# A change to a kernel

A Trainium2 kernel in raw Bass. Each change is traced through the code before it is run; then its result is given, and at the end why.

## The inputs

From the reference program:

~~~python
D_MODEL = 1024
BATCH = 1
SEQ = 1024
DEPTH = 1
DEC_BATCH = 8
DEC_SEQ = 1
PAST_LEN = 8192
PAGE_SIZE = 128
D_MIX = D_MODEL
D_HGRN = D_MIX // 2
D_S5 = D_MIX - D_HGRN
HGRN_HEAD_DIM = 128
HGRN_HEADS = D_HGRN // HGRN_HEAD_DIM
HGRN_CHUNK = 64
S5_GROUP_CH = 16
S5_GROUPS = D_S5 // S5_GROUP_CH
S5_STATE = 64
D_FF = ((8 * D_MODEL // 3 + 127) // 128) * 128
CONV_W = 3
D_IN_PROJ = 4 * D_HGRN + D_S5
ALPHA = (2 * DEPTH) ** 0.25
BETA = (8 * DEPTH) ** -0.25
LN_EPS = 1e-5
RMS_EPS = 1e-6
F_FLOOR = 1e-20
kernel_name = "hymba_hgrn2_s5_convffn_deepnorm_step"
~~~

The reference program's inputs, by name, type and shape:

~~~text
x_prompt: float32 [1, 1024, 1024]
x_sample: float32 [8, 1, 1024]
state_hgrn: float32 [1, 8, 4, 128, 128]
state_s5_re: float32 [1, 8, 32, 64]
state_s5_im: float32 [1, 8, 32, 64]
cache_ffn_conv: float32 [1, 8, 2, 5632]
w_in: float32 [1, 1024, 2560]
hgrn_lb_logits: float32 [1, 512]
hgrn_norm_g: float32 [1, 128]
s5_lambda_re: float32 [1, 32, 64]
s5_lambda_im: float32 [1, 32, 64]
s5_log_dt: float32 [1, 32]
s5_b_re: float32 [1, 32, 64, 16]
s5_b_im: float32 [1, 32, 64, 16]
s5_c_re: float32 [1, 32, 16, 64]
s5_c_im: float32 [1, 32, 16, 64]
s5_d: float32 [1, 512]
w_glu: float32 [1, 512, 512]
w_out: float32 [1, 1024, 1024]
ln1_g: float32 [1, 1024]
ln1_b: float32 [1, 1024]
w_ffn_up: float32 [1, 1024, 5632]
ffn_conv_w: float32 [1, 3, 5632]
ffn_conv_b: float32 [1, 5632]
w_ffn_down: float32 [1, 2816, 1024]
ln2_g: float32 [1, 1024]
ln2_b: float32 [1, 1024]
~~~

## The kernel

This version passes the check below. Parts that the changes do not touch are left out, as marked.

~~~python
import concourse.bass as bass
from concourse import mybir
from contextlib import ExitStack
F32 = mybir.dt.float32
F32R = mybir.dt.float32r
ALU = mybir.AluOpType
ACT = mybir.ActivationFunctionType
P = 128
D = 1024
KD = D // P
TP = 1024
NS = 8
# ... lines 13 to 16 left out
CH = 128
NC = TP // CH
# ... lines 19 to 22 left out
PR = GC // 2
# ... lines 24 to 83 left out
def order():
# ... lines 85 to 180 left out
    values = iter([NC, *range(NC)])
# ... lines 182 to 302 left out
    before, user = {}, {}
# ... lines 304 to 330 left out
def layer(nc, xT, w_units, w_v, w_glu, w_out, w_up, w_dn, s5q, s5p, dskip, lbl, normg, lnp, convp, s0, cache_old,
          yT, hp, s5st, cache_new, hs, cache_row0):
    ctx = ExitStack()
    with ctx:
        def sb(name, shape, dt=F32, c=ctx):
            return c.enter_context(nc.sbuf_tensor(name, shape, dt))
        def sem(name):
            return ctx.enter_context(nc.semaphore(name))
# ... lines 339 to 351 left out
        psum = ctx.enter_context(nc.psum_tensor("psum", [P, 8, 512], F32))
        ph1 = ExitStack()
        masks = sb("masks", [P, ACT_LEVEL, SB], mybir.dt.int8, ph1)
        V, Vs = sb("V", [P, NC, 512], F32, ph1), sb("Vs", [P, P], F32, ph1)
# ... lines 356 to 370 left out
        KS = sb("KS", [P, 2, P], F32, pa)
# ... lines 372 to 375 left out
        dk = sb("dk", [P, HEADS, 2], F32, pa)
        eye16 = sb("eye16", [P, 16], F32, pa)
# ... lines 378 to 384 left out
        def head(i):
            return {"FZ": sb(f"FZ{i}", [P, T], F32, pb), "Q": sb(f"Q{i}", [P, T], F32, pb),
                    "SG": sb(f"SG{i}", [P, T], F32, pb), "K": sb(f"K{i}", [P, T], F32, pb),
                    "QP": sb(f"QP{i}", [P, TP], F32, pb), "DP": sb(f"DP{i}", [P, TP], F32, pb),
                    "SC": sb(f"SC{i}", [P, NC, CH], F32, pb)}
        even = head(0)
        odd = {x: sb(f"{x}1", [P, NC, CH] if x == "SC" else [P, TP if x in ("QP", "DP") else T], F32, pb)
# ... lines 392 to 394 left out
        KT = KTQ[:, 0:TP].rearrange("p (c n) -> p c n", c=NC)
        DG = sb("DG", [P, NC, SB], F32, pb)
        S_all = sb("S_all", [P, NC + 1, P], F32, pb)
# ... lines 398 to 445 left out
        small_in, consts, dconsts, lbd, lbe = sems("small_in consts dconsts lbd lbe")
# ... lines 447 to 453 left out
        p_dt, p_e, p_ang, p_sin, wb_ready, ca_ready, k_ready = sems("p_dt p_e p_ang p_sin wb_ready ca_ready k_ready")
# ... lines 455 to 482 left out
        def banks(slot):
            return psum[:, 3 * slot:3 * slot + 3, 0:CW]
        v_all = V[:, :, :].rearrange("p c n -> p (c n)")
        xb = [x[:, 0:T] for x in st] + [v_all[:, T * i:T * i + T] for i in range(X_BUFS - 3)]
        half_w = slice(0, KD * P // 2), slice(KD * P // 2, KD * P)
# ... lines 488 to 503 left out
        def block_of(j):
            return slice(SB * j, SB * j + SB)
        def keys(l):
            return SB - LEVELS[l - 1] if l > 1 else SB
        def blk(b):
            return slice(CW * b, CW * b + CW)
# ... lines 510 to 541 left out
        def quarter(b):
            return slice(QW * b, QW * b + QW)
# ... lines 544 to 557 left out
                return TH[:, 2 * p + ("T3", "T2").index(x[:2]), :, :]
            return rows({"T1": XH, "T4": XL}[x[:2]], 0, 2 * p + 1)
        def gated(buf, k):
            if k < NK:
                return {"H": AH, "L": AL}[buf][:, k, :]
            return {"H": XH, "L": XL}[buf][:, k - NK, :]
        held_row = JT - 2
        def a_row(j):
            return RS[:, :] if j == held_row else hb[0][:, :]
        def static_source(n):
            if n < GLU_N:
                return w_units[n], KD * P
            if n < OUT_N:
                return w_glu[n - GLU_N], HEADS * P
            return w_out[n - OUT_N], KD * P
        def stored(i, n):
            return st_out[i], 16 * len([m for m in range(min(n, DIRECT[0])) if m % 3 == i])
        @block.sync
        def _(sp):
            def load_weights(n, slot, src, width):
                if not isinstance(n, int) or n >= 2:
                    sp.wait_ge(lo_done, n - 1)
                sp.dma_start(raw[slot][:, 0:width], src).then_inc(loaded[slot], 16)
            def load_x(k):
                if k >= X_BUFS:
                    sp.wait_ge(x_lo, k - X_BUFS + 1)
                sp.dma_start(xb[k % X_BUFS], xT[k]).then_inc(row_in[k], 16)
            def store_unit(n):
                sp.wait_ge(*evacuated(n))
                dst = uscr[n] if n < F_N else fscr[n - F_N]
                sp.dma_start(dst, st[n % 3][:, 0:T]).then_inc(st_out[n % 3], 16)
            def load_u(c):
                sp.wait_ge(st_out[c % 3], 16 * (c // 3 + 1))
                if c == 0:
                    sp.wait_ge(consts, 1)
                else:
                    sp.wait_ge(*filled(("s5_y", c - 1, 3)))
                v = uscr[c].rearrange("(g j) n -> j g n", j=16)
                for s in range(L):
                    sp.dma_start(U[16 * s:16 * s + 16, :, NS:NS + NL], v[:, :, NL * (7 - s):NL * (8 - s)]).then_inc(u_in, 16)
                sp.dma_start(U[16 * 7:16 * 8, :, 0:NS], v[:, :, TP:T]).then_inc(u_in, 16)
                sp.dma_start(U[0:16, :, NS + NL:UC], v[:, :, TP:T]).then_inc(u_in, 16)
            load_x(0)
            sp.dma_start(raw[0][:, half_w[0]], w_units[0][:, half_w[0]]).then_inc(w0_in, 16)
            sp.dma_start(lam[:, :, :].rearrange("p f n -> p (f n)"), s5q).then_inc(lam_in, 16)
            load_x(1)
            sp.dma_start(raw[0][:, half_w[1]], w_units[0][:, half_w[1]]).then_inc(loaded[0], 16)
            load_x(2)
            load_weights(1, 1, w_units[1], KD * P)
            for k in range(3, X_BUFS):
# ... lines 608 to 613 stand in the diff
                sp.dma_start(prm[c][:, :], s5p[c]).then_inc(prm_in[c], 16)
            for k in range(X_BUFS, KD):
                load_x(k)
            load_weights(2, 0, w_units[2], KD * P)
            sp.wait_ge(x_lo, X_BUFS)
            for k in range(KD):
                if k == X_BUFS:
                    sp.wait_ge(x_lo, KD)
                sp.dma_start(V[:, k, :], w_v[k]).then_inc(row_in[k], 16)
            sp.dma_start(XS[:, :, :], xT[:, :, TP:T].rearrange("k p n -> p k n")).then_inc(xs_in, 16)
            sp.dma_start(cache_row0, cache_old[:, 1, :]).then_inc(row0_out, 16)
            for step in ORDER:
                kind, c = step[0], step[1]
                if kind == "unit":
                    if c < DIRECT[0]:
                        store_unit(c)
                    if c + 3 < FFN_N:
                        src, width = static_source(c + 3)
                        load_weights(c + 3, (c + 3) % 2, src, width)
                elif kind == "s5_prep" and 0 < c < HEADS - 1:
                    sp.wait_ge(s5_full, c)
                    sp.dma_start(prm[(c + 1) % 2][:, :], s5p[c + 1]).then_inc(prm_in[(c + 1) % 2], 16)
                elif kind == "s5_k":
                    load_u(c)
                elif kind == "s5_d" and step[2] == 0:
                    sp.wait_ge(k_ready, 2 * (c + 1))
                    if c:
                        sp.wait_ge(*filled(("s5_y", c - 1, 3)))
                    for s in range(L):
                        for r in range(PR):
                            sp.dma_start(TM[16 * (7 - s):16 * (8 - s), 2 * r:2 * r + 2, 16 * s:P],
                                         KS[32 * r:32 * r + 16, :, 0:P - 16 * s]).then_inc(t_in, 16)
                elif kind == "s5_y" and step[2] == 2:
                    sp.wait_ge(s5_full, c + 1)
                    sp.dma_start(s5st[c], s5o[:, :, :, :]).then_inc(s5_out, 16)
                    sp.wait_ge(*freed(("s5_y", c, 3)))
                    sp.wait_ge(*freed(("s5_y", c, 2)))
                    sp.dma_start(yscr[c], Ysb[:, :, :].rearrange("p g n -> p (g n)")).then_inc(ys_out, 16)
                elif kind == "hp_load":
                    if c == 0:
                        sp.wait_ge(*filled(("values", NC - 1, "")))
                    elif c >= 2:
                        sp.wait_ge(*filled(("o", c - 2, "s")))
                    for i, dst in enumerate((FZ, Q)):
                        n = unit_of(i, c)
                        if n not in DIRECT:
                            sp.wait_ge(*stored(n % 3, n + 1))
                            sp.dma_start(dst[c % 2][:, :], fscr[n - F_N]).then_inc(fq_in[c % 2], 16)
                    if c:
                        n = unit_of(2, c - 1)
# ... lines 664 to 667 left out
                elif kind == "values" and c == NC:
                    sp.wait_ge(*freed((kind, c, "")))
                    for j in range(4):
                        sp.dma_start(vscr[:, P * j:P * j + P], Vs[32 * j:32 * j + NS, :]).then_inc(vs_out, 16)
# ... lines 672 to 684 left out
                elif kind == "save":
# ... lines 686 to 688 left out
                    sp.dma_start(hp[c], S_all[:, NC, :]).then_inc(hp_saved, 16)
# ... lines 690 to 827 left out
        def _(act):
# ... lines 829 to 832 left out
            def split_hi(n, count, slot, width):
# ... lines 834 to 836 left out
                me(act.activation(wh[slot][:, 0:width], raw[slot][:, 0:width], ACT.Copy), hi_done)
            def out_hi(m):
                act.wait_ge(stage_in[m - 2], 16)
                act.wait_ge(*freed(("kv", HEADS - 1, 1)))
                me(act.activation(WOH[m - 2][:, :], WOR[m - 2][:, :], ACT.Copy), wo_hi)
            for k in range(KD):
                act.wait_ge(row_in[k], 16)
                me(act.activation(XH[:, k, :], xb[k % X_BUFS], ACT.Copy), x_hi)
                if k == 0:
                    act.wait_ge(w0_in, 16)
                    me(act.activation(wh[0][:, half_w[0]], raw[0][:, half_w[0]], ACT.Copy), w0_hi)
                if k == 1:
                    act.wait_ge(loaded[0], 16)
                    me(act.activation(wh[0][:, half_w[1]], raw[0][:, half_w[1]], ACT.Copy), hi_done)
                if k == 2:
                    split_hi(1, 1, 1, KD * P)
            act.wait_ge(lbd, 1)
            me(act.activation(lbt[:, 1, :], lbt[:, 1, :], ACT.Exp), lbe)
            def use(name):
                b, k = USES[name]
                act.wait_ge(fill[b], k + 1)
                return psum[:, 6 + b, :], (free[b], k + 1)
            for step in ORDER:
                kind, c = step[0], step[1]
                if kind == "unit":
                    s, h = c % 2, c // 2
                    act_unit = c < OUT_N
                    if act_unit:
                        act.wait_ge(mm_done, c + 1)
                    if c < GLU_N:
                        if c in DIRECT:
                            if c == DIRECT[0]:
                                act.wait_ge(*filled(("o", 1, "s")))
                            else:
                                act.wait_ge(o_full, NB * 2)
                            dst = (Q, SG)[c - DIRECT[0]][1][:, :]
                        else:
                            if c >= 3:
                                act.wait_ge(st_out[c % 3], 16 * (c // 3))
                            else:
                                act.wait_ge(x_lo, KD)
                            dst = st[c % 3][:, 0:T]
                        if c < F_N:
                            for b in range(NB):
                                nn = min(CW, TP - b * CW) // L
                                me(act.activation(dst[:, 0:TP].rearrange("p (t n) -> p n t", t=L)[:, 43 * b:43 * b + nn, :],
                                                  psum[:, 3 * s + b, 0:nn * L].rearrange("p (n t) -> p n t", t=L), ACT.Copy))
                            me(act.activation(dst[:, TP:T], psum[:, 3 * s + 2, CW - NS:CW], ACT.Copy), evacuated(c))
                        elif c == DIRECT[1]:
                            me(act.activation(b3(dst), banks(s), ACT.Sigmoid), evacuated(c))
                            held["exp_and_ln"] = False
                        else:
                            me(act.activation(b3(dst), banks(s), ACT.Copy), evacuated(c))
                    elif c < OUT_N:
                        m = c - GLU_N
                        if m:
                            act.wait_ge(z_ready, m)
                        else:
                            act.wait_ge(g_lo, HEADS)
                        me(act.activation(b3(zb[m]), banks(s), ACT.Sigmoid), evacuated(c))
                        held["exp_and_ln"] = False
                    if act_unit:
                        split_hi(c + 2, h + 2, s, static_source(c + 2)[1])
                elif kind == "out_hi":
                    out_hi(c)
                elif kind == "zh":
                    act.wait_ge(z_ready, c + 1)
# ... lines 904 to 915 stand in the diff
                        me(act.activation(BT[i][:, :, :], ps.rearrange("p (r n) -> p r n", r=PR), ACT.Copy), fr)
                elif kind == "s5_y":
                    if c and step[2] == 0:
                        act.wait_ge(ys_out, 16 * c)
                    for q in (step[2], step[2] + 1):
                        ps, fr = use((kind, c, q))
                        gs = Y_GROUPS[q]
                        me(act.activation(Ysb[:, gs[0]:gs[-1] + 1:2, :], ps[:, 0:len(gs) * (NS + NL)].rearrange(
                            "p (g n) -> p g n", n=NS + NL), ACT.Gelu), fr)
                elif kind == "hp_sig":
                    act.wait_ge(fq_in[c % 2], (32, 32, 64, 48)[c])
                    if c == HEADS - 1:
                        act.wait_ge(*evacuated(DIRECT[0]))
                    fz = FZ[c % 2]
                    held["exp_and_ln"] = False
                    me(act.activation(K[c % 2][:, :], fz[:, :], ACT.Sigmoid, scale=-1.0))
                    me.sync()
                    me(act.activation(fz[:, :], fz[:, :], ACT.Sigmoid), sig_done)
                    if c:
                        act.wait_ge(sg_in, 16 * c)
                        g = SG[(c - 1) % 2]
                        me(act.activation(g[:, :], g[:, :], ACT.Sigmoid), sg_done)
                elif kind == "s0_scale":
                    act.wait_ge(s0_in, 16 * (c + 1))
                    act.wait_ge(qp_ready, c + 1)
                    for b in range(NS):
                        me(act.activation(S0[:, b, :], S0[:, b, :], ACT.Copy, scale=FZ[c % 2][:, TP + b:TP + b + 1]),
                           sf_ready if b == NS - 1 else None)
                elif kind == "level" and step[2] >= ACT_LEVEL:
                    l = step[2]
                    hh = LEVELS[l - 1]
                    ps, fr = use(step)
                    act.wait_ge(lv_ready, len(LEVELS) * c + l)
                    sc = SC[c % 2]
                    if l == ACT_LEVEL:
                        act.wait_ge(*freed(("level", c, ACT_LEVEL - 1)))
                        for j in range(CH // SB):
                            k = block_of(j)
                            me(act.activation(sc[k, :, k], DG[k, :, :], ACT.Copy), dg_used if j == CH // SB - 1 else None)
                    x = ps[:, 0:NC * hh].rearrange("p (c x) -> p c x", x=hh)
                    for k in range(0, CH, 2 * hh):
                        me(act.activation(sc[k:k + hh, :, k + hh:k + 2 * hh], x[k:k + hh], ACT.Copy), fr if k + 2 * hh == CH else None)
                elif kind == "kt":
                    if c:
                        act.wait_ge(o_full, NB * c)
                    for b in range(2):
                        ps, fr = use((kind, c, b))
                        me(act.activation(KT[:, 4 * b:4 * b + 4, :], ps.rearrange("p (c n) -> p c n", c=4), ACT.Copy), fr)
                elif kind == "o":
                    if c:
                        act.wait_ge(o_out, 16 * c)
                    for b in range(2):
                        ps, fr = use((kind, c, b))
                        me(act.activation(O[:, 512 * b:512 * b + 512], ps, ACT.Copy), fr)
                    ps, fr = use((kind, c, "s"))
                    me(act.activation(O[:, TP:T], ps[:, 0:NS], ACT.Copy), fr)
# ... lines 972 to 976 left out
                elif kind == "ms":
# ... lines 978 to 981 left out
                    ps, fr = use(step)
                    me(act.activation(KTQ[:, blk(b)], ps[:, 0:CW], ACT.Ln, bias=eps_rms[:, :]), fr)
                    me.sync()
                    me(act.activation(KTQ[:, blk(b)], KTQ[:, blk(b)], ACT.Exp, scale=-0.5), rms_e)
                elif kind == "gelu":
# ... lines 987 to 989 left out
                    me(act.activation(XH[:, c, 0:TP].rearrange("p (n t) -> p n t", t=L), ys[c][:, NS:NS + NL, :], ACT.Copy))
                    me(act.activation(XH[:, c, TP:T], ys[c][:, 0:NS, 0], ACT.Copy), g_hi)
                elif kind == "mix":
                    act.wait_ge(mm_done, OUT_N)
                    if c < HEADS - 1:
                        act.wait_ge(oa_in[c], 16)
                        me(act.activation(XH[:, c, :], zb[c], ACT.Copy), m_hi)
                    else:
                        b = step[2]
                        act.wait_ge(o_full, NB * c + b + 1)
                        me(act.activation(XH[:, c, blk(b)], O[:, blk(b)], ACT.Copy), m_hi)
                elif kind == "wv":
                    for k in range(KD):
                        act.wait_ge(row_in[k], 32)
                        me(act.activation(WVH[:, k, :], V[:, k, :], ACT.Copy), wv_hi)
# ... lines 1005 to 1015 left out
            def hi(w):
# ... lines 1017 to 1036 left out
                act.activation(dst, src, ACT.Copy).then_inc(w_hi, 1)
            def layer_norm1():
# ... lines 1039 to 1041 left out
                for b in range(NB):
# ... lines 1043 to 1055 left out
                    me(act.activation(hb[0][:, blk(b)], psum[:, 7, 0:CW], ACT.Ln, bias=eps_ln[:, :]))
                    me.sync()
                    me(act.activation(hb[0][:, blk(b)], hb[0][:, blk(b)], ACT.Exp, scale=-0.5), rstd1)
                    for m in range(KD):
# ... lines 1060 to 1063 left out
                        me(act.activation(XH[:, m, blk(b)], r, ACT.Copy), x1_hi)
            layer_norm1()
            def evacuate_tile(j, s):
# ... lines 1067 to 1076 left out
                act.activation(b3(ub[s][:, 2:2 + T]), banks(s), ACT.Copy).then_inc(u_full, 1)
                act.activation(b3(hb[s][:, :]), banks(s), ACT.Identity, scale=cp[s][:, 2:3], bias=cp[s][:, 3:4]).then_inc(h_full[s], 1)
            def take(j, name, group, s, b, bank):
                act.wait_ge(group_done, group_count(j, group))
                act.wait_ge(conv_done, 2 * (j - 1) + s + 1)
                act.activation(ubq(s, b), psum[:, bank, 0:QW], ACT.Copy).then_inc(piece, 1)
# ... lines 1083 to 1095 left out
            def gated_hi(j):
# ... lines 1097 to 1100 left out
                act.activation(gated("H", j - PARTS[q][0]), a_row(j), ACT.Copy).then_inc(a_hi, 1)
            def high(x):
# ... lines 1103 to 1105 left out
                act.activation(t_high(x), t_sums(x), ACT.Copy).then_inc(t_hi, 1)
            for s in range(2):
                evacuate_tile(0, s)
            for (kind, j), before, nxt in zip(STAGES[1:], STAGES, STAGES[2:] + [None]):
# ... lines 1110 to 1192 left out
                else:
                    act.wait_ge(group_done, group_count(JT - 1, GROUPS[-1][0]))
                    gated_hi(held_row)
                    for m in range(2, KD):
# ... lines 1197 to 1201 left out
                        act.activation(XH[:, m, 0:n], raw[m % 2][:, 0:n], ACT.Copy).then_inc(w_hi, 1)
# ... lines 1203 to 1215 left out
            def inverse(b):
                act.wait_ge(var2, b + 1)
                me(act.activation(hb[0][:, blk(b)], psum[:, 7, 0:CW], ACT.Ln, bias=eps_ln[:, :]))
# ... lines 1219 to 1334 left out
        def _(pe):
            def product(slot, k, xh, xl, b, first, last):
                w_h, w_l = wh[slot][:, k * P:(k + 1) * P], wl[slot][:, k * P:(k + 1) * P]
                for p_, (w, x) in enumerate(((w_h, xh), (w_h, xl), (w_l, xh))):
                    ins = nc.tensor.matmul(psum[:, 3 * slot + b, 0:CW], w, x[:, k, blk(b)],
                                           start=(first and p_ == 0), stop=(last and p_ == 2))
                return ins
            def products(slot, k, xh, xl, first, last, needs=((), (), ())):
                w_h, w_l = wh[slot][:, k * P:(k + 1) * P], wl[slot][:, k * P:(k + 1) * P]
                for p_, (w, x) in enumerate(((w_h, xh), (w_h, xl), (w_l, xh))):
                    for event in needs[p_]:
                        pe.wait_ge(*event)
                    for b in range(NB):
                        ins = nc.tensor.matmul(psum[:, 3 * slot + b, 0:CW], w, x[:, k, CW * b:CW * b + CW],
                                               start=(first and p_ == 0), stop=(last and p_ == 2))
                return ins
            class Use:
                def __init__(self, name):
# ... lines 1353 to 1355 left out
                    self.ps = psum[:, 6 + self.b, :]
                def done(self, ins):
                    ins.then_inc(fill[self.b], 1)
            def out_rows(i, rows):
                m, b = OUTS[i]
                for k in rows:
                    w_h, w_l = (w[m - 2][:, k * P:(k + 1) * P] for w in (WOH, WOL))
                    for p_, (w, x) in enumerate(((w_h, XH), (w_h, XL), (w_l, XH))):
                        last = nc.tensor.matmul(psum[:, out_bank(i), 0:CW], w, x[:, k, blk(b)],
# ... lines 1365 to 1369 left out
            for step in ORDER:
# ... lines 1371 to 1401 left out
                elif kind == "values":
                    cols = slice(c * P, c * P + P)
                    u = Use((kind, c, ""))
                    if c == NC:
                        pe.wait_ge(xs_in, 16)
                    for k in range(KD):
                        if c == NC:
                            pe.wait_ge(row_in[k], 32)
                            for j in range(4):
                                last = nc.tensor.matmul(u.ps[32 * j:32 * j + NS, 0:P], XS[:, k, :], V[:, k, P * j:P * j + P],
# ... lines 1412 to 1469 left out
                elif kind == "level":
# ... lines 1471 to 1479 left out
                    if l == 0:
                        for i in range(NC):
                            for j in range(CH // SB):
                                t = slice(i * CH + SB * j, i * CH + SB * j + SB)
                                last = nc.tensor.matmul(u.ps[block_of(j), i * SB:(i + 1) * SB], K[c % 2][:, t], Q[c % 2][:, t],
                                                        start=True, stop=True)
                    elif l == 1:
                        pairs = neighbours(c).rearrange("p (c j x) -> p c j x", j=CH // SB, x=SB // 2)
                        for j in range(CH // SB):
                            last = nc.tensor.matmul(u.ps[block_of(j), 0:NC * SB // 2].rearrange("p (c x) -> p c x", x=SB // 2),
                                                    ones_rms[:, 0:SB], pairs[:, :, j, :], start=True, stop=True)
                    elif l < ACT_LEVEL:
                        for i in range(NC):
# ... lines 1493 to 1496 left out
                    elif l < len(LEVELS):
                        hh = HB // 2
                        for i in range(NC):
# ... lines 1500 to 1503 left out
                    else:
                        for i in range(NC):
# ... lines 1506 to 1508 left out
                elif kind == "kt":
                    pe.wait_ge(lv_ready, len(LEVELS) * (c + 1))
                    for b in range(2):
                        u = Use((kind, c, b))
                        for i in range(4):
                            t = slice((4 * b + i) * CH, (4 * b + i + 1) * CH)
                            last = nc.tensor.transpose(u.ps[:, i * CH:(i + 1) * CH], K[c % 2][:, t], ident[:, :])
                        u.done(last)
                elif kind == "kv":
                    for b in range(2):
                        pe.wait_ge(*freed(("kt", c, b)))
                        u = Use((kind, c, b))
                        for i in range(4):
                            last = nc.tensor.matmul(u.ps[:, i * P:(i + 1) * P], KT[:, 4 * b + i, :],
                                                    V[:, 4 * b + i, c * P:(c + 1) * P], start=True, stop=True)
                        u.done(last)
                elif kind == "o":
                    pe.wait_ge(*freed(("level", c, len(LEVELS))))
                    for b in range(2):
                        pe.wait_ge(*freed(("kv", c, b)))
                        u = Use((kind, c, b))
                        for i in range(4):
                            k = 4 * b + i
                            o = u.ps[:, i * CH:(i + 1) * CH]
                            nc.tensor.matmul(o, V[:, k, c * P:(c + 1) * P], SC[c % 2][:, k, :], start=True, stop=False)
# ... lines 1534 to 1559 left out
            def mean_x1(b):
# ... lines 1561 to 1563 left out
                nc.tensor.matmul(psum[:, 6, 0:CW], ones_ln[:, :], hb[1][:, blk(b)], start=True, stop=False)
                pe.wait_ge(out_evac, 6 * (b + 1))
                nc.tensor.matmul(psum[:, 6, 0:CW], ones_ln[:, :], R[:, KD - 1, blk(b)], start=False, stop=True).then_inc(mean1, 1)
            def variance_x1(b):
# ... lines 1568 to 1570 left out
                nc.tensor.matmul(psum[:, 7, 0:CW], ones_ln[:, :], sqacc[:, 0, :], start=True, stop=False)
                pe.wait_ge(sq_high, 2 * (b + 1))
                nc.tensor.matmul(psum[:, 7, 0:CW], ones_ln[:, :], sqacc[:, 1, :], start=False, stop=True).then_inc(var1, 1)
# ... lines 1574 to 1605 left out
            def three(bank, w, k, xh, xl, start, stop, go_on=False):
                w_h, w_l = w
                for p_, (a, x) in enumerate(((w_h, xh), (w_h, xl), (w_l, xh))):
                    ins = nc.tensor.matmul(psum[:, bank, 0:CW], a[:, k * P:(k + 1) * P], x, start=(start and p_ == 0), stop=(stop and p_ == 2),
# ... lines 1610 to 1627 left out
            def quarters(bank, w, k, xh, xl, start, stop, go_on):
                w_h, w_l = w
                for p_, (a, x) in enumerate(((w_h, xh), (w_h, xl), (w_l, xh))):
                    ins = nc.tensor.matmul(psum[:, bank, 0:QW], a[:, k * P:(k + 1) * P], x, start=(start and p_ == 0), stop=(stop and p_ == 2),
# ... lines 1632 to 1700 left out
            def group(i, ks):
                m, b = LAST[i]
                bank = LAST_BANKS[i % HELD]
                for k in ks:
                    r = slice(k * P, (k + 1) * P)
                    w_h, w_l = (wh[m][:, r], wl[m][:, r]) if m < 2 else (XH[:, m, r], XL[:, m, r])
                    for p_, (w, x) in enumerate(((w_h, "H"), (w_h, "L"), (w_l, "H"))):
                        last = nc.tensor.matmul(psum[:, bank, 0:CW], w, gated(x, k)[:, blk(b)],
# ... lines 1709 to 1711 left out
            def mean(b):
# ... lines 1713 to 1715 left out
                nc.tensor.matmul(psum[:, 6, 0:CW], ones_ln[:, :], hb[1][:, blk(b)], start=True, stop=False)
                pe.wait_ge(*evacuated_last(KD - 1, b))
                nc.tensor.matmul(psum[:, 6, 0:CW], ones_ln[:, :], R[:, KD - 1, blk(b)], start=False, stop=True).then_inc(mean2, 1)
            def variance(b):
                pe.wait_ge(sq_used, 4 * (b + 1))
                if b:
                    pe.wait_ge(rstd2, b)
                nc.tensor.matmul(psum[:, 7, 0:CW], ones_ln[:, :], sqacc[:, 0, :], start=True, stop=False)
                pe.wait_ge(sq_high, 2 * (NB + b + 1))
                nc.tensor.matmul(psum[:, 7, 0:CW], ones_ln[:, :], sqacc[:, 1, :], start=False, stop=True).then_inc(var2, 1)
            for i in range(HELD):
                m, b = LAST[i]
                if b == 0:
                    pe.wait_ge(*low_done(("last", q, m)))
                if i == 0:
                    pe.wait_ge(a_lo, held_row)
                    pe.wait_ge(mix, mix_count(JT - 1, "C111"))
                if i == NB:
                    pe.wait_ge(mix, mix_count(JT - 1, "C211"))
                group(i, range(NK))
            for k in range(NK, nk):
                pe.wait_ge(a_lo, j0 + k + 1)
                for i in range(HELD):
                    group(i, [k])
            for i in range(HELD, len(LAST)):
                m, b = LAST[i]
                if b == 0:
                    pe.wait_ge(*low_done(("last", q, m)))
                pe.wait_ge(last_evac, i - HELD + 1)
                if (m, b) in ((2, 2), (5, 2)):
                    group(i, range(2))
                    (mean if m == 2 else variance)(1)
                    group(i, range(2, nk))
                else:
                    group(i, range(nk))
                if (m, b) == (3, 1):
                    mean(0)
                elif (m, b) == (6, 1):
                    variance(0)
            mean(NB - 1)
            pe.wait_ge(rstd2, NB - 1)
            for m in range(KD):
                pe.wait_ge(sq2, KD * (NB - 1) + m + 1)
                last = nc.tensor.matmul(psum[:, 7, 0:CW], ones_ln[:, :], square(KD * (NB - 1) + m), start=(m == 0), stop=(m == KD - 1))
            last.then_inc(var2, 1)
        @block.vector
        def _(dve):
            me = Lane(dve, dve_own)
            TT, TS, STT = dve.tensor_tensor, dve.tensor_scalar, dve.scalar_tensor_tensor
            def use(name):
                b, k = USES[name]
                dve.wait_ge(fill[b], k + 1)
                return psum[:, 6 + b, :], (free[b], k + 1)
# ... lines 1769 to 1774 stand in the diff
                me.sync()
            def S(i):
                return sm[:, i, :]
            def powers(A, top):
                m, n = 1, A.shape[2]
                while m < top:
                    w = min(m, top - m)
                    src = A[:, :, :, 1:1 + w]
                    f = [A[:, i, :, m:m + 1].unsqueeze(1).to_broadcast([P, 2, n, w]) for i in range(2)]
                    u_ = [x[:, 0:2 * n * w].rearrange("p (i r n) -> p i r n", i=2, r=n) for x in (ta5, tb5)]
                    me(TT(u_[0], src, f[0], ALU.mult))
                    do(TT(u_[1], src, f[1], ALU.mult))
                    me(TT(A[:, 0, :, m + 1:m + 1 + w], u_[0][:, 0], u_[1][:, 1], ALU.subtract))
                    do(TT(A[:, 1, :, m + 1:m + 1 + w], u_[0][:, 1], u_[1][:, 0], ALU.add))
                    m *= 2
            def s5_angle():
                dve.wait_ge(p_dt, 1)
                dve.wait_ge(lam_in, 16)
                do(TS(S(8), lam[:, 0, :], -1e-4, None, ALU.min))
                me(TT(S(9), lam[:, 1, :], S(0), ALU.mult))
                do(TT(S(1), S(8), S(0), ALU.mult), p_e)
                do(TS(S(10), S(9), INV_TWO_PI, ROUND, ALU.mult, ALU.add))
                do(TS(S(10), S(10), ROUND, None, ALU.subtract))
                do(STT(S(9), S(10), -TWO_PI_1, S(9), ALU.mult, ALU.add))
                do(STT(S(9), S(10), -TWO_PI_2, S(9), ALU.mult, ALU.add))
                do(STT(S(9), S(10), -TWO_PI_3, S(9), ALU.mult, ALU.add))
                me(TS(S(4), S(9), PI_SAFE, -PI_SAFE, ALU.min, ALU.max))
                do(TS(S(11), S(9), 1.5707963267948966, None, ALU.add))
                do(TS(S(12), S(11), 3.141592653589793, -6.283185307179586, ALU.is_gt, ALU.mult))
                do(TT(S(11), S(11), S(12), ALU.add))
                do(TS(S(5), S(11), PI_SAFE, -PI_SAFE, ALU.min, ALU.max), p_ang)
            def s5_param():
                dve.wait_ge(p_sin, 1)
                lim, sin, cos, mag = lam[:, 1, :], S(6), S(7), S(2)
                me(TT(PW[:, 0, :, 1], mag, cos, ALU.mult))
                me(TT(PW[:, 1, :, 1], mag, sin, ALU.mult))
                me(dve.memset(PW[:, 0, :, 0], 1.0))
                me(dve.memset(PW[:, 1, :, 0], 0.0))
                me(dve.memset(E[:, 0, :, 0], 1.0))
                me(dve.memset(E[:, 1, :, 0], 0.0))
                me(TT(S(14), S(8), S(8), ALU.mult))
                do(TT(S(15), lim, lim, ALU.mult))
                ar, ai = PW[:, 0, :, 1], PW[:, 1, :, 1]
                me(TS(S(13), ar, -1.0, None, ALU.add))
                do(TT(S(14), S(14), S(15), ALU.add))
                me(dve.reciprocal(S(14), S(14)))
                me(TT(S(15), S(13), S(8), ALU.mult))
                me(TT(S(16), ai, lim, ALU.mult))
                me(TT(S(17), ai, S(8), ALU.mult))
                do(TT(S(18), S(13), lim, ALU.mult))
                me(TT(S(15), S(15), S(16), ALU.add))
                do(TT(S(17), S(17), S(18), ALU.subtract))
                me(TT(S(5), S(17), S(14), ALU.mult))
                do(TT(S(4), S(15), S(14), ALU.mult))
                x, y = cos, sin
                for i in range(3):
# ... lines 1831 to 1833 left out
                    do(TT(S(27), x, y, ALU.mult))
                    me(TT(ox, S(25), S(26), ALU.subtract))
                    do(TS(oy, S(27), 2.0, None, ALU.mult))
# ... lines 1837 to 1840 left out
            for k in range(KD):
# ... lines 1842 to 1846 left out
                if 1 <= k <= 2:
                    dve.wait_ge(hi_done, k)
                    part = half_w[1] if k == 1 else slice(0, KD * P)
                    me(split(wl[k - 1][:, part], raw[k - 1][:, part], wh[k - 1][:, part]), lo_done)
            dve.wait_ge(small_in, 16 * (3 + PR))
            me(TT(lbt[:, 1, :], lbt[:, 0, :], lbt[:, 0, :], ALU.subtract), lbd)
            dve.wait_ge(lbe, 1)
            me(dve.reciprocal(lbt[:, 2, :], lbt[:, 1, :]))
            me.sync()
            me(TT(lbt[:, 2, :], lbt[:, 2, :], lbt[:, 1, :], ALU.mult))
            me.sync()
            me(TT(lb[:, :], lbt[:, 2, :], lbt[:, 2, :], ALU.subtract))
            me.sync()
            me(TS(oml[:, :], lb[:, :], -1.0, 1.0, ALU.mult, ALU.add))
            def s5_prep(c):
                p5, r4 = prm[c % 2], slice(PR * c, PR * c + PR)
                bre, bim, cre, cim = (p5[:, 64 * i:64 * i + 64].rearrange("p (r j) -> p r j", j=16) for i in range(4))
                PWv = PW[:, :, r4, :]
                dve.wait_ge(prm_in[c % 2], 16 * (c // 2 + 1))
                bc = lambda a: a[:, r4].unsqueeze(2).to_broadcast([P, PR, 16])
                t0, t1 = ([x[:, 64 * i:64 * i + 64].rearrange("p (r j) -> p r j", j=16) for i in range(2)] for x in (ta5, tb5))
                for i, (x, y) in enumerate(((bre, bim), (bim, bre))):
                    me(TT(t0[i], x, bc(S(4)), ALU.mult))
                    me(TT(t1[i], y, bc(S(5)), ALU.mult))
                me.sync()
                if c:
                    dve.wait_ge(*filled(("s5_y", c - 1, 3)))
                me(TT(bb[0][:, :, :], t0[0], t1[0], ALU.subtract))
                do(TT(bb[1][:, :, :], t0[1], t1[1], ALU.add))
                bt = lambda a: a.unsqueeze(3).to_broadcast([P, PR, L + 1, 16])
                bj = lambda a: a.unsqueeze(2).to_broadcast([P, PR, L + 1, 16])
                u0, u1 = (x[:, 0:PR * (L + 1) * 16].rearrange("p (r t j) -> p r t j", r=PR, t=L + 1) for x in (ta5, tb5))
                me(TT(u0, bj(cre), bt(PWv[:, 0]), ALU.mult))
                do(TT(u1, bj(cim), bt(PWv[:, 1]), ALU.mult))
                do(TT(CA[0][:, :, :, :], u0, u1, ALU.subtract))
                me(TT(u0, bj(cre), bt(PWv[:, 1]), ALU.mult))
                do(TT(u1, bj(cim), bt(PWv[:, 0]), ALU.mult))
                do(STT(CA[1][:, :, :, :].rearrange("p r t j -> p (r t j)"), ta5[:, 0:PR * (L + 1) * 16], -1.0,
                       tb5[:, 0:PR * (L + 1) * 16], ALU.mult, ALU.subtract), ca_ready)
                bt = lambda a: a.unsqueeze(3).to_broadcast([P, PR, L, 16])
                bj = lambda a: a.unsqueeze(2).to_broadcast([P, PR, L, 16])
                u0, u1 = (x[:, 0:PR * L * 16].rearrange("p (r t j) -> p r t j", r=PR, t=L) for x in (ta5, tb5))
                if c == 0:
                    dve.wait_ge(consts, 1)
                    do(TT(eye16[:, :], ident[:, 0:16], ident[:, 32:48], ALU.add))
                    do(TT(eye16[:, :], eye16[:, :], ident[:, 64:80], ALU.add))
                    do(TT(eye16[:, :], eye16[:, :], ident[:, 96:112], ALU.add))
                    for j in range(CH // SB):
                        me(dve.tensor_copy(masks[block_of(j), :, :], wide_masks[block_of(j), :, block_of(j)]))
                for i, op in ((0, ALU.subtract), (1, ALU.add)):
                    me(TT(u0, bj(bb[i][:, :, :]), bt(PWv[:, 0, :, 0:L]), ALU.mult))
                    do(TT(u1, bj(bb[1 - i][:, :, :]), bt(PWv[:, 1, :, 0:L]), ALU.mult))
                    do(TT(WB[i].rearrange("p r (t j) -> p r t j", j=16), u0, u1, op), wb_ready if i else None)
            def s5_k(c):
                for q in range(2):
# ... lines 1902 to 1914 stand in the diff
                powers(E[:, :, :, :], NL - 1)
            def s5_d(c):
                r4 = slice(PR * c, PR * c + PR)
                for q in range(2):
                    (pr, fr), (pi, fi) = use(("s5_d", c, f"re{q}")), use(("s5_d", c, f"im{q}"))
                    vr, vi = (x[:, 0:2 * UC].rearrange("p (r n) -> p r n", r=2) for x in (pr, pi))
                    cs, sn = E[:, 0, 2 * q:2 * q + 2, :], E[:, 1, 2 * q:2 * q + 2, :]
                    x0, x1 = (x[:, 0:2 * NL].rearrange("p (r n) -> p r n", r=2) for x in (ta5, tb5))
                    x2, x3 = (x[:, 512:512 + 2 * NL].rearrange("p (r n) -> p r n", r=2) for x in (ta5, tb5))
                    r2 = slice(2 * q, 2 * q + 2)
                    pr_, pi_ = vr[:, :, NS:NS + NL], vi[:, :, NS:NS + NL]
                    me(TT(x0, pr_, cs, ALU.mult))
                    me(TT(x1, pi_, sn, ALU.mult))
                    me(TT(x2, pi_, cs, ALU.mult))
                    me(TT(x3, pr_, sn, ALU.mult))
                    me(dve.tensor_copy(ds_[0][:, r2, :], vr[:, :, NS + NL:UC]), fr)
                    me(dve.tensor_copy(ds_[1][:, r2, :], vi[:, :, NS + NL:UC]), fi)
                    me.sync()
                    me(TT(G5[0][:, r2, :], x0, x1, ALU.add))
                    me(TT(G5[1][:, r2, :], x2, x3, ALU.subtract))
                    me.sync()
                for i in range(2):
                    for r in range(PR):
                        me(dve.tensor_tensor_scan((ta5, tb5)[i][:, r * NL:(r + 1) * NL], sm[:, 3, PR * c + r:PR * c + r + 1].to_broadcast([P, NL]),
                                                  G5[i][:, r, :], 0.0, ALU.mult, ALU.add))
                me.sync()
                gr, gi = (x[:, 0:PR * NL].rearrange("p (r n) -> p r n", r=PR) for x in (ta5, tb5))
                y2, y3 = (x[:, 512:1024].rearrange("p (r n) -> p r n", r=PR) for x in (ta5, tb5))
                cs, sn = E[:, 0, :, :], E[:, 1, :, :]
                me(TT(G5[0][:, :, :], gr, cs, ALU.mult))
                me(TT(G5[1][:, :, :], gi, sn, ALU.mult))
                me(TT(y2, gr, sn, ALU.mult))
                me(TT(y3, gi, cs, ALU.mult))
                me.sync()
                dve.wait_ge(*freed(("s5_w", c, 1)))
                h0 = [prm[c % 2][:, 256 + 32 * i:288 + 32 * i].rearrange("p (r b) -> p r b", b=NS) for i in range(2)]
                me(dve.tensor_copy(H5[0][:, :, 0:NS], h0[0]))
                me(dve.tensor_copy(H5[1][:, :, 0:NS], h0[1]))
                me(TT(H5[0][:, :, NS + 1:HC], G5[0][:, :, :], G5[1][:, :, :], ALU.subtract))
                me(TT(H5[1][:, :, NS + 1:HC], y2, y3, ALU.add), h5_ready)
                me.sync()
                if c:
                    dve.wait_ge(s5_out, 16 * c)
                for i in range(2):
                    me(dve.tensor_copy(s5o[:, i, :, NS:NS + 1], H5[i][:, :, HC - 1:HC]))
                t4 = [x[:, 32 * i:32 * i + 32].rearrange("p (r b) -> p r b", b=NS) for i, x in enumerate((ta5, ta5, ta5, ta5))]
                ar, ai = (PW[:, i, r4, 1:2].to_broadcast([P, PR, NS]) for i in range(2))
                me(TT(t4[0], h0[0], ar, ALU.mult))
                me(TT(t4[1], h0[1], ai, ALU.mult))
                me(TT(t4[2], h0[0], ai, ALU.mult))
# ... lines 1965 to 1975 left out
            def hp_a(h, stage):
# ... lines 1977 to 1988 left out
                me(STT(neighbours(h), k0, float(P), q1, ALU.mult, ALU.mult), qp_ready)
# ... lines 1990 to 1999 left out
            def level(h, l):
# ... lines 2001 to 2006 left out
                ps, fr = use(("level", h, l))
                if l == 0:
                    if h:
                        dve.wait_ge(dg_used, h)
                    me(dve.copy_predicated(DG[:, :, :], masks[:, 0:1, :].to_broadcast([P, NC, SB]),
                                           ps[:, 0:NC * SB].rearrange("p (c n) -> p c n", c=NC)), fr)
# ... lines 2013 to 2017 left out
                me(dve.copy_predicated(half2(DG[:, :, :]), half2(masks[:, l:l + 1, :]).to_broadcast([P, NC, SB // (2 * hh), hh]),
                                       ps[:, 0:NC * SB // 2].rearrange("p (c b x) -> p c b x", c=NC, x=hh)), fr)
                me.sync()
                double(h, hh)
            def kv(h):
                if h:
                    dve.wait_ge(hp_saved, 16 * h)
                for b in range(2):
                    ps, fr = use(("kv", h, b))
                    for i in range(4):
                        k = 4 * b + i
                        me.sync()
                        me(STT(S_all[:, k + 1, :], S_all[:, k, :], decay(h, CH)[:, k:k + 1], ps[:, i * P:(i + 1) * P], ALU.mult, ALU.add),
                           fr if i == 3 else None)
                me.sync()
            def vb(h):
                dve.wait_ge(sf_ready, h + 1)
                dve.wait_ge(vb_in, 16 * (h + 1))
                for k in range(NS):
                    me(STT(S0[:, k, :], VB[:, k, :], K[h % 2][:, TP + k:TP + k + 1], S0[:, k, :], ALU.mult, ALU.add),
                       sn_ready if k == NS - 1 else None)
            def fin(h, b):
# ... lines 2040 to 2046 left out
                me(STT(O[:, blk(b)], O[:, blk(b)], ng[:, :], SG[h % 2][:, blk(b)], ALU.mult, ALU.mult), o_full)
# ... lines 2048 to 2060 left out
            for step in ORDER:
# ... lines 2062 to 2064 left out
                elif kind == "wvl":
                    for k in range(KD):
                        dve.wait_ge(wv_hi, k + 1)
                        me(split(WVL[:, k, :], V[:, k, :], WVH[:, k, :]), wv_lo)
# ... lines 2069 to 2116 left out
                elif kind == "unit" and c >= OUT_N:
# ... lines 2118 to 2120 left out
                    me(STT(b3(R[:, m, :]), b3(R[:, m, :]), ALPHA, banks(c % 2), ALU.mult, ALU.add), evacuated(c))
            def evacuate(i):
# ... lines 2123 to 2126 left out
                me(STT(r, r, ALPHA, psum[:, out_bank(i), 0:CW], ALU.mult, ALU.add), out_evac)
            def center_x1(b):
                dve.wait_ge(mean1, b + 1)
                for m in range(KD):
                    me(TT(R[:, m, blk(b)], R[:, m, blk(b)], psum[:, 6, 0:CW], ALU.subtract), xc1)
# ... lines 2132 to 2218 left out
            def conv(j, s):
# ... lines 2220 to 2223 left out
                STT(h_[:, 0:TP], u_[:, 1:1 + TP], w[:, 1:2], h_[:, 0:TP], ALU.mult, ALU.add)
                STT(h_[:, TP:T], w[:, 12:20], w[:, 1:2], h_[:, TP:T], ALU.mult, ALU.add).then_inc(h0_ready, 1)
                dve.wait_ge(h0_ready, 2 * j + s + 1)
                STT(h_[:, 0:TP], u_[:, 0:TP], w[:, 0:1], h_[:, 0:TP], ALU.mult, ALU.add)
                STT(h_[:, TP:T], w[:, 4:12], w[:, 0:1], h_[:, TP:T], ALU.mult, ALU.add).then_inc(conv_done, 1)
# ... lines 2229 to 2233 left out
            def c11(j, p):
                dve.wait_ge(group_done, group_count(j, f"P2{p}"))
                dve.wait_ge(piece, piece_count(j, f"P1{p}"))
                TT(ubq(0, 2 * p), ubq(0, 2 * p), psum[:, p, 0:QW], ALU.add).then_inc(mix, 1)
            def c22(j, p):
                dve.wait_ge(group_done, group_count(j, f"P7{p}"))
                dve.wait_ge(piece, piece_count(j, f"U4{p}"))
                TT(ubq(1, 2 * p + 1), ubq(1, 2 * p + 1), psum[:, 3 + p, 0:QW], ALU.add).then_inc(mix, 1)
            def c21(j, p):
                dve.wait_ge(group_done, group_count(j, f"P4{p}"))
                dve.wait_ge(piece, piece_count(j, f"U2{p}"))
                TT(ubq(1, 2 * p), ubq(1, 2 * p), psum[:, 3 + p, 0:QW], ALU.add).then_inc(mix, 1)
            combine_rows(0, 0)
            conv(0, 0)
            for (kind, j), before, nxt in zip(STAGES[1:], STAGES, STAGES[2:] + [None]):
# ... lines 2249 to 2312 left out
                elif kind == "down":
                    conv(before[1], 1)
                    for m in range(KD):
# ... lines 2316 to 2318 left out
                        if j == 0:
                            STT(r, r, ALPHA, banks(m % 2), ALU.mult, ALU.add).then_inc(down_evac, 1)
# ... lines 2321 to 2340 left out
            def center(b):
                dve.wait_ge(mean2, b + 1)
                for m in range(KD):
                    dve.wait_ge(*evacuated_last(m, b))
                    me(TT(R[:, m, blk(b)], R[:, m, blk(b)], psum[:, 6, 0:CW], ALU.subtract), xc2)
# ... lines 2346 to 2359 left out
            for i, (m, b) in enumerate(LAST):
                dve.wait_ge(last_done, i + 1)
                dve.wait_ge(row_in[m], 64)
                me(TT(R[:, m, blk(b)], R[:, m, blk(b)], psum[:, LAST_BANKS[i % HELD], 0:CW], ALU.add), last_evac)
# ... lines 2364 to 2430 left out
~~~

## The check

Each version is built for the chip and then run in the instruction-level simulator with its race detector on. The run must end, and the outputs must be finite and agree with the reference within bounds. A version can fail by a data race, a semaphore race, a deadlock, NaN or inf, wrong values, a read of memory that it has not written, or a refusal by the build. The simulator fills memory that was never written with NaN and refuses most reads of bytes that still belong to an earlier tile.

## Change 1, to the kernel above

~~~diff
--- before.py
+++ after.py
@@ -608,6 +608,7 @@
                 load_x(k)
             for src, dst in ((lbl, lbt[:, 0, :]), (normg, ng[:, :]), (lnp, ln_sb[:, :, :])):
                 sp.dma_start(dst, src).then_inc(small_in, 16)
+            sp.wait_ge(dconsts, 1)
             for r in range(PR):
                 sp.dma_start(dk[32 * r:32 * r + 16, :, :], dskip.rearrange("j (c r q) -> r j c q", r=PR, q=2)[r]).then_inc(small_in, 16)
             for c in range(2):
@@ -904,12 +905,7 @@
                     me(act.activation(XH[:, HEADS + c, :], zb[c], ACT.Copy), z_hi)
                 elif kind == "values":
                     ps, fr = use((kind, c, ""))
-                    if c < NC:
-                        me(act.activation(V[:, c, :], ps, ACT.Copy), fr)
-                    else:
-                        for j in range(4):
-                            k = slice(32 * j, 32 * j + NS)
-                            me(act.activation(Vs[k, :], ps[k, 0:P], ACT.Copy), fr if j == 3 else None)
+                    me(act.activation(V[:, c, :] if c < NC else Vs[:, :], ps if c < NC else ps[:, 0:P], ACT.Copy), fr)
                 elif kind == "s5_w":
                     for i in (step[2],):
                         ps, fr = use((kind, c, i))
@@ -1769,6 +1765,8 @@
             me(dve.memset(ones_rms[:, :], 1.0 / P))
             me(dve.memset(ones_ln[:, :], 1.0 / D))
             me(dve.memset(eps_rms[:, :], RMS_EPS))
+            me(dve.memset(dk[:, :, :], 0.0))
+            me(dve.memset(psum[:, 6:8, 0:P], 0.0))
             me(dve.memset(eps_ln[:, :], LN_EPS), dconsts)
             def do(ins, event=None):
                 me(ins, event)
@@ -1902,13 +1900,9 @@
                     ps, fr = use(("s5_k", c, q))
                     if c:
                         dve.wait_ge(t_in, 16 * L * PR * c)
-                    for r in range(PR):
-                        k = slice(32 * r, 32 * r + 16)
-                        me(dve.tensor_copy(KS[k, q, :], ps[k, 0:P]), fr if r == PR - 1 else None)
+                    me(dve.tensor_copy(KS[:, q, :], ps[:, 0:P]), fr)
                     me.sync()
-                    for r in range(PR):
-                        k = slice(32 * r, 32 * r + 16)
-                        me(STT(KS[k, q, 0:16], eye16[k, :], dk[k, c, q:q + 1], KS[k, q, 0:16], ALU.mult, ALU.add), k_ready if r == PR - 1 else None)
+                    do(STT(KS[:, q, 0:16], eye16[:, :], dk[:, c, q:q + 1], KS[:, q, 0:16], ALU.mult, ALU.add), k_ready)
                 r4 = slice(PR * c, PR * c + PR)
                 me(dve.tensor_copy(E[:, 0, :, 1], S(23)[:, r4]))
                 do(dve.tensor_copy(E[:, 1, :, 1], S(24)[:, r4]))
~~~

### Trace

1. The diff, in order.
 - SP queue: `sp.wait_ge(dconsts, 1)` goes in after three `small_in` loads and before the PR loads of `dk`.
 - ACT `values`: the last chunk, four copies of 8 rows into `Vs`, becomes one copy of all 128 rows, `ps[:, 0:P]` into `Vs[:, :]`. Chunks below NC keep their copy. `fr` increments once either way.
 - DVE start: two memsets are added ahead of the `eps_ln` memset, on `dk[:, :, :]` and on `psum[:, 6:8, 0:P]` (banks 6 and 7, 512 bytes of each).
 - DVE `s5_k`: four 16-row copies become one 128-row copy, and four STTs become one, followed by a sync through `do`. It touches `KS`, `eye16`, `dk`, `fr` and `k_ready`.

2. Sizes. `Y_GROUPS`, `PR = GC // 2` and the quadrant steps of 32 fit PR = 4: 16 channels times 8 groups is 128 rows. `dk` rows loaded by DMA are 0-15, 32-47, 64-79 and 96-111. Rows 16-31 of each quadrant had no writer before; now the memset writes them.

3. Can the memset of `dk` land on top of the DMA data? The memset precedes `me(dve.memset(eps_ln[:, :], LN_EPS), dconsts)` on DVE. The Trainium skill's PSUM page calls VectorE's queue strict FIFO, and its VectorE page says a later op's start is held behind the drain of the earlier one, while warning that this is not a visibility fence for a same-engine read-after-write. Here the signal sits on the `eps_ln` memset, one instruction behind the psum memset, two behind `dk`. The increment that posts `dconsts` fires when the `eps_ln` memset completes, so with the `dk` memset ahead of it in that queue it covers the `dk` memset too. SP waits for it before the first `dk` load, so the DMA writes come second.

4. Does the new SP wait block anything? DVE's first six instructions are memsets with no printed wait ahead of them. They need neither SP nor any DMA. `dconsts` reaches 1, SP goes on to `dk`, `prm` and the remaining x rows. `small_in` still totals 3 + 4 increments of 16 = 112, which is `16 * (3 + PR)`. The wait on DVE comes long after the increment, so no cycle forms.

5. Does the psum memset race with the first PE writes into banks 6 and 7? The `values` iterator begins with NC. For it PE has `pe.wait_ge(xs_in, 16)` and, at k = 0, `pe.wait_ge(row_in[k], 32)`. The second increment of `row_in[0]` comes from the V load, which SP issues after `sp.wait_ge(x_lo, X_BUFS)`. `x_lo` comes from splits that DVE issues after its memsets. The `XS` load follows `x_lo` = KD. So the chain is memset, split, SP, DMA, PE. If an S5 step were first instead, it would need `ca_ready` or `wb_ready`, both posted by DVE later still. Units use slots 0 and 1, banks 0 to 5. The later pool users on PE follow in its program order. The head of the PE stream is left out; its printed pieces write 6 and 7 only through `Use` in this phase. ACT and DVE read these banks only after `fill`.

6. Is the memset legal? It is a VectorE write of fp32 to PSUM, at 4-byte alignment, with a step of one bank between two runs of 128. `psum` is `[P, 8, 512]` F32, so partitions come from dim 0. The kernel already reads three banks in one operand (`banks(slot)`). The skill states a one-bank limit for a matmul output and none for a VectorE output. A small doubt about a two-bank write stays.

7. Last `values` chunk. PE writes `u.ps[32 * j:32 * j + NS, 0:P]`: rows 0-7, 32-39, 64-71, 96-103. ACT now reads all 128 rows, cols 0-127. Rows 8-31 and their like hold the memset zeros, or what an earlier user of the bank left. The columns read, 0:P, equal the columns set to zero, in both banks, so whichever bank `USES` assigns is covered. A `start=True` matmul clears bits, not data, by the skill's PSUM page, so the zeros remain readable. SP reads only `Vs[32 * j:32 * j + NS, :]`, after `freed((kind, c, ""))`; the junk rows have no printed reader. The single `fr` now follows one instruction that covers every row.

8. `s5_k`, c = 0, q = 0. The 128-row copy reads cols 0:P of its bank: rows 32r to 32r+15 from PE, the others zeros or earlier results. Columns match the memset again. c = 3, q = 1 reads leftovers of previous users, such as S5 steps or projections, which are written and belong to this same never-freed tensor. Nothing else is writing the bank, since `use` waits on `fill` and PE waits on `free` before its next turn.

9. The STT, on all rows. `eye16[:, :]` is built over 128 rows from `ident` at c == 0 in `s5_prep`, which posts `ca_ready` that `s5_k` needs. For p = 32r + 16 and above, cols 0:16, 32:48, 64:80 and 96:112 of `ident` are zero, so `eye16` is zero there. `dk` is zero there too, giving 0 * 0 + KS, a finite number if the leftovers are finite. Without the memset, the STT would have read `dk` rows that were never written; it is present. Live rows compute what they did.

10. Could a leftover be inf? Level products are masked by `copy_predicated`, but they are products of bounded gates and finite queries by the printed lines; parts of the level inputs are left out. The `TM` DMA (`KS[32 * r:32 * r + 16, ...]`) never reads `KS` rows 16-31.

11. Counts. `k_ready` rose once per q before (at r == 3) and does so now, so `2 * (c + 1)` still holds: 2 at c = 0, 8 at c = 3. `fr` is once per q. `me.sync()` between copy and STT is kept, so the read of KS after its write is fenced. `dve.wait_ge(t_in, 16 * L * PR * c)` still stands before KS is overwritten. No removed line carried a wait.

12. Does the early memset of `dk` hit another tensor at its address? DMA already wrote those columns at this early time, and a tensor reserves its columns on every partition, so the space was already `dk`'s.

13. Weighing. The riskiest new access is the full-partition read of `ps[:, 0:P]`; the line that closes it is `me(dve.memset(psum[:, 6:8, 0:P], 0.0))`, ordered ahead of PE through `x_lo` and `row_in` for `values` and through `ca_ready` for `s5_k`. The `dk` overwrite is closed by `sp.wait_ge(dconsts, 1)`. The residue is the unseen start of PE's stream and the two-bank memset. The forecast is a pass.

Verdict before the run: it passes the check (chance of passing: 90 in 100).

### Result

The version passed the check. It also gave the right result on a Trainium2 chip.

## Why change 1 passed

A near version read memory that it had not written, or went out of bounds:

~~~text
RuntimeError: Attempt to read data for psum tensor psum (id: 1) accessed memory that's partially uninitialized
~~~

From that version to this one:

~~~diff
--- before.py
+++ after.py
@@ -609,4 +609,5 @@
             for src, dst in ((lbl, lbt[:, 0, :]), (normg, ng[:, :]), (lnp, ln_sb[:, :, :])):
                 sp.dma_start(dst, src).then_inc(small_in, 16)
+            sp.wait_ge(dconsts, 1)
             for r in range(PR):
                 sp.dma_start(dk[32 * r:32 * r + 16, :, :], dskip.rearrange("j (c r q) -> r j c q", r=PR, q=2)[r]).then_inc(small_in, 16)
@@ -1765,4 +1766,6 @@
             me(dve.memset(ones_ln[:, :], 1.0 / D))
             me(dve.memset(eps_rms[:, :], RMS_EPS))
+            me(dve.memset(dk[:, :, :], 0.0))
+            me(dve.memset(psum[:, 6:8, 0:P], 0.0))
             me(dve.memset(eps_ln[:, :], LN_EPS), dconsts)
             def do(ins, event=None):
~~~

The wider reads are where this could most easily break. For the last `values` chunk PE fills only `u.ps[32 * j:32 * j + NS, 0:P]`, 8 rows of each 32, while ACT now copies all of `ps[:, 0:P]`. In `s5_k`, DVE likewise copies all 128 rows, where the removed copies took 16 of each 32.

The line that keeps this right is `me(dve.memset(psum[:, 6:8, 0:P], 0.0))`. Every `use` returns `psum[:, 6 + b, :]`, and both widened reads take columns 0:P, so each byte read is written beforehand. The near version lacks this memset, and its message names `psum` as "partially uninitialized". The first such read is that of the `s5_k` step with c = 0. The message gives only the tensor. That unwritten memory is refused is the checker's rule. The Trainium skill's PSUM page says `first_mm` clears bits, not data, so the zeros survive the matmuls.

The near version also lacks the `dk` memset, without which the full-row STT would read `dk` rows 16-31 of each quadrant unwritten (not run alone). That memset must not erase loaded values: `sp.wait_ge(dconsts, 1)` holds the `dk` DMAs until the `eps_ln` memset, issued after it, has signalled. The extra rows never leave: the printed DMAs take `Vs[32 * j:32 * j + NS, :]` and `KS[32 * r:32 * r + 16, ...]`.

The trace in hindsight. The forecast was right. Steps 5 and 7 decided it, by ordering the PSUM memset ahead of PE and matching its columns to those read.

Step 9 rightly places the building of `eye16` in `s5_prep`, but its "which posts ca_ready that s5_k needs" is no ordering argument. The STT into `CA[1]` posts `ca_ready` before `eye16` is built, so that event does not cover it. DVE builds and reads `eye16` itself, with each add issued through `do`, which syncs.

Step 10 is wrong to offer `copy_predicated` as a mask on the leftovers: it masks what is written into `DG`, not what stays in the PSUM bank. Its last point, that the `TM` DMA never reads those rows of `KS`, stands.

Step 5 rested on left-out lines for the head of PE's stream, the DVE splits that post `x_lo` and the S5 waits; step 9 for the contents of `ident`; step 10 for the level inputs. The passing run removes the doubt about the two-bank memset in step 6, and the chip run gave the right result with it.

To carry over. When per-quadrant copies are merged into one full-partition instruction, check that every extra row and column read has an earlier writer, in PSUM and in each scalar operand. Check too that any memset added for this is ordered before the DMA and matmul writes to the same tensor.
